# A change to a kernel

A Trainium2 kernel in raw Bass. Each change is traced through the code before it is run; then its result is given, and at the end why.

## The inputs

From the reference program:

~~~python
D_MODEL = 1024
BATCH = 1
SEQ = 256
DEPTH = 2
CHUNK = 64
Q_BLOCK = 128
NORM_EPS = 1e-6
RWKV_HEADS = 8
RWKV_HEAD_DIM = 64
RWKV_WIDTH = RWKV_HEADS * RWKV_HEAD_DIM
DECAY_LORA = 64
ICLR_LORA = 64
GATE_LORA = 128
DECAY_SCALE = math.exp(-0.5)
LNX_EPS = 64e-5
MLA_HEADS = 8
Q_LORA = 384
KV_LORA = 256
QK_NOPE = 64
QK_ROPE = 32
V_HEAD = 64
ROPE_THETA = 10000.0
D_FF = 2816
N_EXPERTS = 8
TOP_K = 2
D_FF_EXPERT = 3584
N_DENSE = (DEPTH + 1) // 2
N_MOE = DEPTH // 2
SHIFT_SIZES = (RWKV_WIDTH, RWKV_WIDTH, RWKV_WIDTH, DECAY_LORA, ICLR_LORA, GATE_LORA)
REST_SIZES = (Q_LORA, KV_LORA, QK_ROPE, D_MODEL, D_MODEL)
SHIFT_WIDTH = sum(SHIFT_SIZES)
IN_WIDTH = SHIFT_WIDTH + sum(REST_SIZES)
HEAD_DIM = 64
A_HEADS = 8
IDX_HEADS = 4
IDX_DIM = 64
TOPK_MAX = 256
B_HEADS = 4
B_VDIM = 2 * HEAD_DIM
D_A = A_HEADS * HEAD_DIM
D_B = B_HEADS * B_VDIM
FFN_HIDDEN = -(-8 * D_MODEL // (3 * 256)) * 256
EPS = 1e-6
DENSE_Q_BLOCK = 128
SPARSE_Q_BLOCK = 32
POS_OFFSET_MAX = 4096
def setup_inputs(seed=0):
    out = dict(first_inputs(seed))
    for name, value in second_inputs(seed + 1).items():
        if name != "x":
            out[name + "_2"] = value
    return out
def setup_inputs(seed=0):
    import zlib
    import numpy as np
    out = dict(_drawn_inputs(seed))
    spreads = {}
    factors = {'a0': 3.275,
     'k_k': 4.222,
     'lnx_g': 3.534,
     'lnx_b': 4.752,
     'q_norm': 7.506,
     'kv_norm': 3.501,
     'router_b': 3.096,
     'a_q_norm_2': 8.0,
     'a_k_norm_2': 8.0,
     'idx_k_norm_2': 3.684,
     'b_q_norm_2': 4.416,
     'b_k_norm_2': 4.991,
     'b_subln_2': 3.488}
    for name, (base, spread) in spreads.items():
        noise = np.random.default_rng([zlib.crc32(name.encode()), seed]).standard_normal(out[name].shape)
        drawn = base * np.exp(spread * noise) if base else spread * noise
        out[name] = __import__('jax').numpy.asarray(drawn.astype(out[name].dtype))
    for name, factor in factors.items():
        out[name] = (out[name] * factor).astype(out[name].dtype)
    return out
~~~

## The kernel

This version passes the check below. Parts that the changes do not touch are left out, as marked.

~~~python
import math
from contextlib import ExitStack
import numpy as np
import concourse.bass as bass
import concourse.mybir as mybir
F32 = mybir.dt.float32
I32 = mybir.dt.int32
ALU = mybir.AluOpType
ACT = mybir.ActivationFunctionType
AX = mybir.AxisListType
P = 128
T = 256
TT = T // P
D = 1024
KD = D // P
# ... lines 16 to 36 left out
NJ = 6
# ... lines 38 to 162 left out
        self.before, self.per = list(self.done), per
# ... lines 164 to 167 left out
def build(nc, A, out):
    ctx = ExitStack()
    with ctx:
        def sb(name, shape, dt=F32):
            return ctx.enter_context(nc.sbuf_tensor(name, shape, dt))
        def sem(name):
            return ctx.enter_context(nc.semaphore(name))
# ... lines 175 to 178 left out
        ones = sb("ones", [P, P])
# ... lines 180 to 187 left out
        mod = sb("mod", [P, 24])
# ... lines 189 to 199 left out
        bank = [ctx.enter_context(nc.psum_tensor(f"bank{i}", [P, 512], F32)) for i in range(NB)]
        accum = ctx.enter_context(nc.psum_tensor("accum", [P, KD, T], F32))
        area = [b[:, :] for b in bank] + [accum[:, 2 * i:2 * i + 2, :].rearrange("p j t -> p (j t)") for i in range(4)]
# ... lines 203 to 206 left out
        dve_step, act_step = sem("dve_step"), sem("act_step")
        silu_ready = sem("silu_ready")
        acc_full = sem("acc_full")
# ... lines 210 to 249 left out
        x_squared, squares_added = sem("x_squared"), sem("squares_added")
        state_ready = sem("state_ready")
        tanh_w = sem("tanh_w")
        up_in = sem("up_in")
# ... lines 254 to 260 stand in the diff
        def one(name):
            sent[name] = sent.get(name, 0) + 1
            return 1
# ... lines 264 to 267 left out
            def next_of(name, per=1):
                k = heard[who, name] = heard.get((who, name), 0) + per
                return k
            def read_out(key):
                b, k, per = used_banks[key]
                return drained[b], count(k + 1, per)
            def full(key):
                b, k, per = used_banks[key]
                return filled[b], count(k + 1, per)
            def stepped():
                steps[0] += 1
                return steps[0]
            return reg, count, next_of, read_out, full, stepped
        def psum_of(key):
            return area[used_banks[key][0]]
        def reader_of(key):
            return drained[used_banks[key][0]]
# ... lines 285 to 291 left out
        def c(name, lo=0, hi=None):
            a, w = CONST[name]
            return con[:, a + lo:a + (w if hi is None else hi)]
# ... lines 295 to 300 left out
        def col1(l, name, j=0, n=1):
            i = V1[name] + j
            return pv[:, l, i:i + n]
# ... lines 304 to 331 left out
        sq = h
# ... lines 333 to 347 left out
        wide_at = y_at + NJ * D
# ... lines 349 to 352 left out
        pick_out = sh[:, 6:12, :]
# ... lines 354 to 357 left out
        hid_e = sg[:, 0:12, :].rearrange("p (j b) t -> p j (b t)", j=NJ)
        copies = [sg[:, 12:16, :].rearrange("p (b m) t -> p b (m t)", b=2), up]
        def hidT(j, lo, hi):
            return h[:, 2 * j:2 * j + 2, :].rearrange("p m t -> p (m t)")[:, lo:hi] if j < 4 else \
                qa[:, 2 * j - 8:2 * j - 6, :].rearrange("p m t -> p (m t)")[:, lo:hi]
# ... lines 363 to 369 left out
        def y_of(j):
            return W4[:, y_at + j * D:y_at + (j + 1) * D]
# ... lines 372 to 383 left out
        xg, sqg = tiles(18, 8), sg[:, 0:8, :]
        picked, placed, unpicked = words(16), words(16), words(16)
        keys, ranks, ids, key_of, left, most, more, need = (words(8) for _ in range(8))
        upto, before, base, nth_at, nth_rank = (words(8) for _ in range(5))
# ... lines 388 to 408 left out
        def _(pe):
# ... lines 410 to 412 left out
            def mm(o, lhsT, rhs, start=True, stop=True, last=False, skip=False):
                ins = nc.tensor.matmul(o, lhsT, rhs, start=start, stop=stop, skip_group_check=skip)
                if wide_release and not last:
                    ins.then_inc(wide_used[wide_release.pop(0)], 1)
                elif release and not last:
                    ins.then_inc(ring_used[release.pop(0)], 1)
                return ins
            def take(key):
                b, k, per = used_banks[key] = banks.next()
                if k or per:
                    pe.wait_ge(drained[b], count(k, per))
                return bank[b], filled[b]
# ... lines 425 to 446 left out
            def piece(kc, n=None):
# ... lines 448 to 450 left out
                return s, (lambda k0, lo, hi: ring[:, s, k0 * n + lo:k0 * n + hi])
# ... lines 452 to 455 left out
            def sumsq(tag, groups, src=sq, take=take):
                pe.wait_ge(squared, next_of("squared"))
                for g, js in enumerate(groups):
                    t, f = take(tag + (g,))
                    contract(t[:, 0:T], len(js), lambda k: ones[:, :], lambda k: src[:, js[k], :]).then_inc(f, 1)
# ... lines 461 to 465 left out
            def mod_piece(l, i, q):
                s, w = piece(8)
                for k in range(KD):
                    g = 32 * (k % 4)
                    ins = mm(accum[g:g + 32, mod_at[l, i], :], cpad[:, k, 11 - q:43 - q], w(k, 0, 256),
                             q == 0 and k < 4, q == 11 and k >= 4, last=q == 11 and k == KD - 1, skip=True)
# ... lines 472 to 474 left out
            def mod_columns(l, i, at=None):
                at = mod_at[l, i] + 1 if at is None else at
                pe.wait_ge(mod_copied, next_of("mod_copied"))
                for m in range(2):
                    ins = mm(accum[:, at, 12 * m:12 * m + 12], mod_rows[l, i][:, m * P:(m + 1) * P],
                             c("pick_q"), last=True, skip=True)
                ins.then_inc(mod_full, 1)
            def attention(tag, q_of, k_of, v_of, rows, take_scores, beside=None):
# ... lines 483 to 500 left out
                for hd in range(n):
# ... lines 502 to 514 left out
                    mm(o, v_of(hd, 0), pT[:, hd % 2, 0:T], True, False, last=True, skip=True)
                    mm(t[rows(hd), P:T], v_of(hd, 1), pT[:, hd % 2, T:T + P], False, True, last=True,
                       skip=True).then_inc(f, 1)
            def first_norm_sums(tag):
                place = []
                def pair(p):
# ... lines 521 to 523 left out
                    pe.wait_ge(x_squared, next_of("x_squared"))
                    for k in (2 * p, 2 * p + 1):
                        ins = mm(t[:, 0:T], ones[:, :], sq[:, k, :], k == 0, k == KD - 1, last=k == KD - 1)
                    if p == 3:
                        ins.then_inc(f, 1)
                return pair
            def zeroed_columns(key, take=take):
                t, f = take(key)
                mm(t[:, 0:TT], zeros, con[:, 0:TT], True, False, skip=True)
                return t, f
            def column_sums(t, k, src, by, final=False):
                for a in range(TT):
                    ins = mm(t[:, a:a + 1], src[:, k, a * P:(a + 1) * P], by, False, final, last=final, skip=True)
                return ins
# ... lines 538 to 543 left out
            def norm_sums(tag, take=take, single=False):
                def pair(p):
# ... lines 546 to 548 left out
                    one_ = ones[:, 0:1]
                    if single:
                        pe.wait_ge(squares_added, next_of("squares_added"))
                        column_sums(t, 0, sq, one_)
                        pe.wait_ge(x_squared, next_of("x_squared", 4))
                        column_sums(t, 6, sq, one_)
                        pe.wait_ge(x_squared, next_of("x_squared"))
                    else:
                        pe.wait_ge(squares_added, next_of("squares_added"))
                        column_sums(t, 0, sq, one_)
                        column_sums(t, 1, sq, one_)
                        pe.wait_ge(x_squared, next_of("x_squared", 3))
                        column_sums(t, 4, sq, one_)
# ... lines 562 to 567 stand in the diff
            def two_norm_sums():
                def pair(p):
# ... lines 570 to 584 stand in the diff
                return pair
            def normed_h(k):
                pe.wait_ge(h_ready, next_of("h_ready"))
# ... lines 588 to 597 left out
            def project(tag, kt, src, pair=None):
                n = 2048 // kt
                for q in range(D // n):
                    s, w = piece(kt)
                    for m in range(n // P):
# ... lines 603 to 605 left out
                        if pair and at in (2, 4, 6):
                            pair(at // 2 - 1)
                    release.append(s)
                if pair:
                    pair(3)
# ... lines 611 to 622 left out
            def ffn_down(key, b):
                s2, w2 = piece(2)
                for k in range(2):
                    pe.wait_ge(*read_out(key + (k,)))
                    for m in range(KD):
                        mm(accum[:, m, :], w2(k, m * P, m * P + P), hid[:, b, k, :], False, False,
                           last=(k == 1 and m == KD - 1), skip=True)
                release.append(s2)
            def ffn_last(key, b, pair):
                s2, w2 = piece(2)
                for k in range(2):
                    pe.wait_ge(*read_out(key + (k,)))
# ... lines 635 to 642 stand in the diff
                release.append(s2)
                for p in (2, 3) if pair else ():
                    pair(p)
            def fold_mods():
                t, f = take(("mods",))
                pe.wait_ge(mod_used[23 % 3], 8)
                for n in range(24):
                    w, q = divmod(n, 12)
                    g = 32 * (q % 4)
                    ins = mm(t[g:g + 32, w * T:(w + 1) * T], cpad[:, KD, 11 - q:43 - q], mod_part[:, n, :], q < 4, q >= 8,
                             last=True, skip=True)
                ins.then_inc(f, 1)
            def folded_columns():
                pe.wait_ge(*read_out(("mods",)))
                t, f = take(("mod_columns",))
                for w in range(2):
                    for m in range(2):
                        ins = mm(t[:, 24 * w + 12 * m:24 * w + 12 * m + 12], mods_rows[:, w * T + m * P:w * T + (m + 1) * P],
                                 c("pick_q"), last=True, skip=True)
                ins.then_inc(f, 1)
            def ffn(key, rows, pair):
                n, mods = FF // FW, key == ("ffn", 0)
                for i in range(n):
# ... lines 666 to 670 left out
                    for b in range(0 if i else 4):
                        mm(accum[:, 2 * b:2 * b + 2, :].rearrange("p m t -> p (m t)"), zeros, con[:, 0:512],
                           True, False, skip=True)
# ... lines 674 to 677 left out
                ffn_last(key + (n - 1,), (n - 1) % 2, pair)
# ... lines 679 to 684 left out
            def turn_picks(n):
                t, f = take_at(("picks", n), 4 + n % 2)
                for j in range(2):
                    for a in range(TT):
                        at = (2 * n + j) * P
                        ins = nc.tensor.transpose(t[:, j * T + a * P:j * T + (a + 1) * P], pick_in[:, a, at:at + P], ident)
                ins.then_inc(f, 1)
            def combine(m):
                for j in range(NJ):
                    ins = mm(accum[:, m, :], y_of(j)[:, m * P:(m + 1) * P], pick_out[:, j, :], j == 0, j == NJ - 1,
                             last=j == NJ - 1, skip=True)
                return ins
            def experts(norm):
                for a in range(TT):
                    for g in range(2):
# ... lines 700 to 711 left out
                mm(t[:, 0:4], ones[0:64, :], small[0:64, 0:4], last=True).then_inc(f, 1)
# ... lines 713 to 716 left out
                mm(t[:, 8:16], ones[:, :], router["sel"](0), False, True, last=True)
                mm(t[:, 16:24], ones[:, :], router["sel"](0), True, False, last=True)
                mm(t[:, 16:24], ones[:, :], router["sel"](1), False, True, last=True).then_inc(f, 1)
# ... lines 720 to 726 left out
                way = [pe.value_load(place_ids[0:1, EXPERTS + q:EXPERTS + q + 1], min_val=0, max_val=EXPERTS - 1)
                       for q in range(NJ)]
                pe.wait_ge(grouped, next_of("grouped"))
                def gather_dynamic(k):
                    t, f = take_at(("dynamic", k), 4 + k % 2)
                    contract(t[:, 0:NJ * STRIP].rearrange("p (j i) -> p j i", i=STRIP), TT,
                             lambda a: h_nat[:, a, k * P:(k + 1) * P], lambda a: first_slots(pick_in[:, a, :]))
                    contract(t[:, NJ * STRIP:NDYN * STRIP], TT,
                             lambda a: h_nat[:, a, k * P:(k + 1) * P], lambda a: pick_in[:, a, LATE:]).then_inc(f, 1)
                gather_dynamic(0)
                def weights(n, s):
# ... lines 738 to 741 left out
                    if q < NJ:
                        return w[:, bass.ds(way[q] * WAYS, WAYS)]
                    return copies[n % 2][:, q - SPARE, :]
                for n, (kind, i, k) in enumerate(PIECES):
# ... lines 746 to 752 left out
                    for j in range(NJ):
                        key = ("e" + kind, i, j) if kind != "d" else ("ed", i, k // 4, j)
                        if first:
                            if kind == "d" and k == 0:
                                if i == CHUNKS_E - 1:
                                    for m in range(j + 1 if j else 0, min(j + 2, NJ)):
# ... lines 759 to 762 left out
                        for c4 in range(4):
# ... lines 764 to 768 left out
                            ins = mm(o[r, 0:WAYS], tokens, weights(n, s), first, last, last=last and c4 == 3, skip=True)
# ... lines 770 to 781 left out
                for j in range(NJ):
                    pe.wait_ge(*read_out(("ed", CHUNKS_E - 1, 0, j)))
                for m in range(KD):
                    if m == 4:
# ... lines 786 to 792 stand in the diff
                norm(3)
            pe.wait_ge(ident_in, next_of("ident_in", 16))
            pe.wait_ge(c_in, next_of("c_in", 16))
            t, f = take(("c",))
# ... lines 797 to 823 left out
            for l in range(2):
                rest_at, mods_at, held = [0], [0], [None]
                def rest_tile():
# ... lines 827 to 832 left out
                    lo, M, at = tile
                    t, f = take_upper(("in", l, at))
                    contract(t[0:M, 0:T], KD, lambda k: w(k, lo, lo + M), lambda k: h[:, k, :]).then_inc(f, 1)
# ... lines 836 to 856 left out
                for _, n, ms in B1_PIECES:
                    s, w = piece(8, n)
                    for lo, M, at in ms:
                        t, f = take(("in", l, at))
                        contract(t[0:M, 0:T], KD, lambda k: w(k, lo, lo + M),
                                 lambda k: h[:, k, :] if i else normed_h(k)).then_inc(f, 1)
                        if lo:
# ... lines 864 to 947 left out
                for ch in range(NCH):
# ... lines 949 to 973 left out
                    for hd in range(HEADS):
# ... lines 975 to 977 left out
                        mm(o, Bn[rc, a, hc], U[rc, a, hc], True, False, last=True, skip=True)
                        ins = mm(o, Kn[rc, a, hc], Vn[rc, a, hc], False, True, last=True, skip=True)
# ... lines 980 to 984 left out
                for a in range(TT):
                    ts = [take(("yl", l, 2 * a + cp)) for cp in range(2)]
                    for hd in range(HEADS):
# ... lines 988 to 991 left out
                        for cp, rc in halves:
                            mm(ts[cp][0][r, at], U[rc, a, hc], RB4[a][rc, i, :], True, False, last=True, skip=True)
                        for cp, rc in halves:
                            ins = mm(ts[cp][0][r, at], Vn[rc, a, hc], RK4[a][rc, i, :], False, True, last=True, skip=True)
# ... lines 996 to 1023 left out
                for i in range(4):
                    t, f = take(("kn_", l, i))
                    for k in range(2):
                        for half in range(2):
                            at = (2 * i + half) * P
                            ins = mm(t[64 * half:64 * half + 64, 0:T], w(k, at, at + 64), qa[:, 3 + k, :], k == 0, k == 1,
                                     last=k == 1, skip=True)
# ... lines 1031 to 1057 left out
                else:
                    pe.wait_ge(router_in, next_of("router_in", 32))
                    t, f = take(("logit_parts",))
                    for k in range(KD):
                        r = slice(STRIP * (k % 4), STRIP * (k % 4 + 1))
# ... lines 1063 to 1069 stand in the diff
                    pe.wait_ge(squared, next_of("squared"))
                    sums(("hn", l, g), blk, n, sq2, take_beside)
                def head_turns(i):
# ... lines 1073 to 1106 left out
                def gate_tiles(tag, hd):
                    for m in GATES_AT[tag][hd + 1]:
# ... lines 1109 to 1112 left out
                        lo = m % 2 * P
                        contract(t[:, 0:T], KD, lambda k: w(k, lo, lo + P), lambda k: h[:, k, :]).then_inc(f, 1)
# ... lines 1115 to 1118 left out
                def beside_a(hd):
                    gate_tiles("A", hd)
                    if hd == 0:
                        pe.wait_ge(squared, next_of("squared"))
                        sums(("yb2", l), ones[:, :], 4, sq2, take_beside)
                for _, n, kind in B2_PIECES:
# ... lines 1125 to 1137 left out
                    elif kind == "idx":
                        t, f = take(("tr", l, 10))
                        for k in range(KD):
                            for half in range(2):
                                ins = mm(t[64 * half:64 * half + 64, 0:T], w(k, 0, 64), h[:, k, :], k == 0, k == KD - 1,
                                         last=k == KD - 1, skip=True)
# ... lines 1144 to 1176 left out
                pe.wait_ge(*read_out(("A", l, "o", 7)))
                project(("ua", l), 4, oA2)
                pe.wait_ge(merged, next_of("merged"))
# ... lines 1180 to 1186 stand in the diff
                    t, f = take(("out", a, g))
                    for i in range(4):
                        ins = nc.tensor.transpose(t[:, i * P:(i + 1) * P], x[:, g * 4 + i, a * P:(a + 1) * P], ident)
                    ins.then_inc(f, 1)
        @block.scalar
        def _(act):
            reg, count, next_of, read_out, full, stepped = counts_of("act")
            def fn(o, i, f, **kw):
                return nc.scalar.activation(o, i, f, **kw)
            def square_pair(p):
                fn(sq[:, 2 * p:2 * p + 2, :], x[:, 2 * p:2 * p + 2, :], ACT.Square).then_inc(x_squared, one("x_squared"))
# ... lines 1198 to 1218 left out
            def table_of_roots():
                fn(ncol[:, 9:10], ones[:, 0:1], ACT.Sqrt)
            def projected_squares(name, l):
# ... lines 1222 to 1226 left out
                for k in (6, 7):
                    act.wait_ge(*read_out((name, l, k)))
# ... lines 1229 to 1237 stand in the diff
                    fn(h[:, j, :], h[:, j, :], ACT.Identity, bias=shifts[:, j:j + 1]).then_inc(h_ready, one("h_ready"))
            def attention(tag, beside=None):
# ... lines 1240 to 1303 left out
            def mod_copy(l, i):
                act.wait_ge(mod_summed, next_of("mod_summed"))
                fn(mod_rows[l, i], accum[:, mod_at[l, i], :], ACT.Copy).then_inc(mod_copied, one("mod_copied"))
# ... lines 1307 to 1316 left out
            for l in range(2):
# ... lines 1318 to 1326 left out
                shift_h(mod[:, 0:8])
# ... lines 1328 to 1347 left out
                def lora():
                    for j in range(RJ):
                        act.wait_ge(*full(("w", l, j)))
                        nc.scalar.activation(dec[:, j, :], psum_of(("w", l, j))[:, 0:T], ACT.Sigmoid, bias=col1(l, "w0", j)
                                             ).then_inc(reader_of(("w", l, j)), 1)
                    for j in range(RJ):
                        act.wait_ge(*full(("a", l, j)))
                        nc.scalar.activation(icl[:, j, :], psum_of(("a", l, j))[:, 0:T], ACT.Sigmoid, bias=col1(l, "a0", j)
# ... lines 1356 to 1360 left out
                for i, m in enumerate([at for _, _, ms in B1_PIECES for _, _, at in ms]):
# ... lines 1362 to 1370 left out
                    elif i == 6:
# ... lines 1372 to 1374 left out
                        fn(sqk[:, :, :], kk[:, :, :], ACT.Square).then_inc(squared, one("squared"))
# ... lines 1376 to 1411 left out
                for ch in range(NCH):
# ... lines 1413 to 1424 left out
                    if ch == 1:
                        act.wait_ge(*read_out(("in", l, 18)))
                        fn(sqa[:, :, :], qa[:, 0:5, :], ACT.Square).then_inc(squared, one("squared"))
# ... lines 1428 to 1437 left out
                fn(ysq[:, :, :], yT[:, :, :], ACT.Square).then_inc(squared, one("squared"))
# ... lines 1439 to 1457 left out
                shift_h(mod[:, 0:8])
# ... lines 1459 to 1461 left out
                else:
# ... lines 1463 to 1481 left out
                    for k in range(KD):
                        t = psum_of(("dynamic", k))
                        act.wait_ge(*full(("dynamic", k)))
                        fn(first_slots(hgT[:, k, :]), t[:, 0:NJ * STRIP].rearrange("p (j i) -> p j i", i=STRIP), ACT.Copy)
                        fn(hgT[:, k, LATE:], t[:, NJ * STRIP:NDYN * STRIP], ACT.Copy).then_inc(reader_of(("dynamic", k)), 1)
                    act.wait_ge(weighted, next_of("weighted"))
                    for kind, i in PHASES:
                        if kind == "g":
                            for j in range(NJ if i else 0):
                                act.wait_ge(*full(("eht", i - 1, j)))
                                fn(hidT(j, 0, FE), psum_of(("eht", i - 1, j)), ACT.Copy).then_inc(reader_of(("eht", i - 1, j)), 1)
                            for j in range(NJ):
                                act.wait_ge(*full(("eg", i, j)))
                                fn(hid_e[:, j, :], psum_of(("eg", i, j)), ACT.Silu).then_inc(reader_of(("eg", i, j)), 1)
                            if not i:
                                for q in range(3):
                                    act.wait_ge(*full(("picks", q)))
                                    fn(pick_out[:, 2 * q:2 * q + 2, :], psum_of(("picks", q)).rearrange("p (j t) -> p j t", t=T),
                                       ACT.Copy).then_inc(reader_of(("picks", q)), 1)
                    for j in range(NJ):
                        act.wait_ge(*full(("eht", CHUNKS_E - 1, j)))
                        fn(hidT(j, 0, FE), psum_of(("eht", CHUNKS_E - 1, j)), ACT.Copy).then_inc(reader_of(("eht", CHUNKS_E - 1, j)), 1)
# ... lines 1504 to 1513 stand in the diff
                if l:
                    column_roots(("m1", l, 0), 0)
                def head_squares(i):
                    g, n = HN_GROUPS[i]
                    fn(sq2[:, 0:n, :], qk[:, g:g + n, :], ACT.Square).then_inc(squared, one("squared"))
# ... lines 1519 to 1607 left out
                fn(sq2[:, :, :], oB2[:, :, :], ACT.Square).then_inc(squared, one("squared"))
# ... lines 1609 to 1614 left out
            next_of("x_ready", 4)
# ... lines 1616 to 1626 left out
        def _(dve):
# ... lines 1628 to 1630 left out
            def tt(o, a, b, op):
                return V.tensor_tensor(o, a, b, op)
            def ts(o, a, s1, s2=None, op0=ALU.mult, op1=ALU.add):
                return V.tensor_scalar(o, a, s1, s2, op0, op1) if s2 is not None else V.tensor_scalar(o, a, s1, None, op0)
            def stt(o, a, s, b, op0, op1):
                return V.scalar_tensor_tensor(out=o, in0=a, scalar=s, in1=b, op0=op0, op1=op1)
# ... lines 1637 to 1653 left out
            def full_norm(key, dst, gains, done, name, first=False):
# ... lines 1655 to 1659 left out
                for j in range(KD):
                    stt(dst[:, j, :], x[:, j, :], gains[:, j:j + 1], by, MUL, MUL).then_inc(done, one(name))
                if not first:
                    rows_read(key)
            def add_squares(p, both=False, more=1, until=2):
                tiles = [sq, sqg] if both else [sq]
                if p == 0 or p > until:
                    return
                dve.wait_ge(x_squared, next_of("x_squared", len(tiles) * (2 if p == 1 else 1)))
                for t in tiles:
# ... lines 1670 to 1676 stand in the diff
                if p == 2:
                    for t in tiles:
                        ins = tt(t[:, 0, :], t[:, 0, :], t[:, 1, :], ADD)
                    ins.then_inc(squares_added, one("squares_added"))
                    next_of("x_squared", more * len(tiles))
            def mod_sum(dst, l, i, first=0, last=12, nth=None, at=None):
                dve.wait_ge(mod_full, nth or mod_nth[l, i])
                at = mod_at[l, i] + 1 if at is None else at
                halves = accum[:, at, 0:24].rearrange("p (m q) -> p q m", m=2)[:, first:last, :]
                tt(dst[:, 2 * first:2 * last].rearrange("p (q m) -> p q m", m=2), halves,
                   col1(l, f"ada_b{i}", 2 * first, 2 * (last - first)).rearrange("p (q m) -> p q m", m=2), ADD
                   ).then_inc(dve_step, 1)
                dve.wait_ge(dve_step, stepped())
            def modulation(l, i):
                if l and not i:
                    V.tensor_copy(mod[:, :], mod_next[:, :]).then_inc(dve_step, 1)
                    dve.wait_ge(dve_step, stepped())
                elif l:
                    V.tensor_copy(mod[:, :], mod_last[:, :]).then_inc(dve_step, 1)
                    dve.wait_ge(dve_step, stepped())
                elif i:
                    mod_sum(mod, l, i)
                else:
                    mod_sum(mod, 0, 0, 0, MOD_NOW, 1, 3)
                stt(gain[:, :], mod[:, 8:16], 1.0, col1(l, ("norm_mix", "norm_ffn")[i], 0, 8), ADD, MUL
                    ).then_inc(dve_step, 1)
                dve.wait_ge(dve_step, stepped())
            def attention(tag, lam=None, beside=None):
                sm, pb, pT, oT, mask, scale, n, comps = attention_plan(tag)
                def scaled(u):
# ... lines 1707 to 1709 left out
                    stt(sm[:, b, :], t[:, 0:384], scale, mask, MUL, ADD).then_inc(reader_of(tag + ("s", u)), 1)
# ... lines 1711 to 1715 left out
                def normed(u):
# ... lines 1717 to 1722 left out
                    if comps == 2 and u % 2:
# ... lines 1724 to 1726 left out
                        stt(p0[:, 0:P], p[:, 0:P], r[:, 0:1], p0[:, 0:P], MUL, ADD)
                        stt(p0[:, P:3 * P], p[:, P:3 * P], r[:, 1:2], p0[:, P:3 * P], MUL, ADD).then_inc(probs, one("probs"))
# ... lines 1729 to 1761 left out
            def part_of_mod(n):
                b = n % 3
                dve.wait_ge(mod_loaded[b], (n // 3 + 1) * 16)
                for k in range(KD):
                    w, by, to = mod_in[b][:, k * T:(k + 1) * T], cpad[:, k, 11:12], mod_part[:, n, :]
                    ins = stt(to, w, by, to, MUL, ADD) if k else ts(to, w, by)
# ... lines 1768 to 1771 left out
            def folded_sums():
                dve.wait_ge(*full(("mod_columns",)))
                t = psum_of(("mod_columns",))
                for w, dst in enumerate((mod_next, mod_last)):
                    ins = tt(dst[:, :].rearrange("p (q m) -> p q m", m=2),
                             t[:, 24 * w:24 * w + 24].rearrange("p (m q) -> p q m", m=2),
                             col1(1, f"ada_b{w}", 0, 24).rearrange("p (q m) -> p q m", m=2), ADD)
# ... lines 1779 to 1796 left out
            def add_y(i, n):
                for j in range(NJ):
                    dve.wait_ge(*full(("ed", i, n, j)))
                    t, y = psum_of(("ed", i, n, j)), y_of(j)[:, n * 512:(n + 1) * 512]
# ... lines 1801 to 1820 left out
            def on_picks(a, static, dyn, own, op):
# ... lines 1822 to 1829 left out
                tt(dst, dst if own else over(c("row"), NJ), each(dyn[:, a, 0:NJ], STRIP), op)
                dst = pick_in[:, a, LATE:].rearrange("p (s i) -> p s i", i=STRIP)
                return tt(dst, dst if own else over(c("row"), 3), each(dyn[:, a, NJ:NDYN], STRIP), op)
            def route():
                index = c("index")
                ts(unpicked, picked, -UNSEL, UNSEL + 1.0, MUL, ADD).then_inc(selected, one("selected"))
                dve.wait_ge(selected, sent["selected"])
# ... lines 1837 to 1859 left out
                dve.wait_ge(grouped, sent["grouped"])
# ... lines 1861 to 1905 left out
            dve.wait_ge(cpad_zeroed, sent["cpad_zeroed"])
# ... lines 1907 to 1909 left out
            def rotary_angles():
# ... lines 1911 to 1914 left out
                for b in range(2):
                    for k, (add_turn, add_angle) in enumerate(((0.25, math.pi / 2), (0.0, 0.0))):
# ... lines 1917 to 1926 left out
                        stt(o, n_, -TWO_PI_HI, o, MUL, ADD).then_inc(dve_step, 1)
                        dve.wait_ge(dve_step, stepped())
                        stt(o, n_, -(TWO_PI - TWO_PI_HI), o, MUL, ADD).then_inc(dve_step, 1)
# ... lines 1930 to 1943 left out
            for l in range(2):
# ... lines 1945 to 1954 left out
                dve.wait_ge(scaled_h, sent["scaled_h"])
# ... lines 1956 to 1992 left out
                stt(k_, bon[:, :, :], 1.0, k_, ADD, MUL).then_inc(dve_step, 1)
# ... lines 1994 to 2011 left out
                dve.wait_ge(values_ready, sent["values_ready"])
# ... lines 2013 to 2062 left out
                def latent_norms():
                    inverse_root([("qa", l, 0), ("qa", l, 1)], rs, 2)
                    for j in range(5):
                        g = col1(l, "q_norm", j) if j < 3 else col1(l, "kv_norm", j - 3)
                        ins = stt(qa[:, j, :], qa[:, j, :], g, rs[:, j // 3, :], MUL, MUL)
                    ins.then_inc(qnormed, one("qnormed"))
                for ch in range(NCH):
# ... lines 2070 to 2077 left out
                    dve.wait_ge(state_ready, sent["state_ready"])
# ... lines 2079 to 2094 left out
                for g in range(2):
# ... lines 2096 to 2098 left out
                    stt(y, t[:, 0:512].rearrange("p (j t) -> p j t", t=T), -1.0 / 64, y, MUL, ADD).then_inc(reader_of(("ymean", l, g)), 1)
# ... lines 2100 to 2120 left out
                def gated_tiles(ms):
                    for m in ms:
# ... lines 2123 to 2125 left out
                def beside_head(hd):
                    if hd == 0:
# ... lines 2128 to 2130 left out
                        for j in range(RJ):
                            ins = ts(yT[:, j, :], yT[:, j, :], col1(l, "lnx_g", j), col1(l, "lnx_b", j))
# ... lines 2133 to 2151 left out
                for m in range(KD):
                    dve.wait_ge(*full(("wo", l, m)))
                    t = psum_of(("wo", l, m))
                    stt(x[:, m, :], t[:, 0:T], mod[:, 16 + m:17 + m], x[:, m, :], MUL, ADD).then_inc(reader_of(("wo", l, m)), 1)
                    if m in (4, 6):
                        add_squares(m // 2 - 1, more=2)
# ... lines 2158 to 2163 left out
                else:
# ... lines 2165 to 2187 left out
                    stt(tied, nth_tied, 2.0, tied, ALU.is_le, MUL).then_inc(dve_step, 1)
# ... lines 2189 to 2192 left out
                    for kind, i in PHASES:
                        if kind == "u":
                            for j in range(NJ):
                                dve.wait_ge(*full(("eu", i, j)))
                                dve.wait_ge(*read_out(("eg", i, j)))
                                tt(hid_e[:, j, :], psum_of(("eu", i, j)), hid_e[:, j, :], MUL).then_inc(reader_of(("eu", i, j)), 1)
# ... lines 2199 to 2217 stand in the diff
                    full_norm(("m1", l, 0), h, col2(l, "attn_norm", 0, 8), h_ready, "h_ready")
                else:
                    inverse_columns(("m1", 0, 0))
                    inverse_columns(("nf", 0), 4)
                    by = rows_of(("m1", 0, 0))
                    for j in range(KD):
                        stt(h[:, j, :], xg[:, j, :], col2(0, "attn_norm", j), by, MUL, MUL
# ... lines 2225 to 2227 left out
                    for j in range(KD):
                        ins = tt(x[:, j, :], xg[:, j, :], by, MUL)
# ... lines 2230 to 2238 left out
                def selection_scores(lo, hi, a):
                    s = sc[:, lo:hi]
                    ts(s, rl[:, 0, lo:hi], iwt[:, a, 0:1]).then_inc(dve_step, 1)
                    dve.wait_ge(dve_step, stepped())
                    for hd in range(1, 4):
                        stt(s, rl[:, hd, lo:hi], iwt[:, a, hd:hd + 1], s, MUL, ADD).then_inc(dve_step, 1)
                        dve.wait_ge(dve_step, stepped())
                    tt(s, s, c("causal", lo, hi), ADD).then_inc(dve_step, 1)
                    dve.wait_ge(dve_step, stepped())
                    V.tensor_copy(wk[:, lo:hi], s).then_inc(dve_step, 1)
                    dve.wait_ge(dve_step, stepped())
                m8 = small[:, 48:56]
                def selection_rounds(lo, hi, first, last):
                    for r in range(first, last):
                        V.max(m8, wk[:, lo:hi]).then_inc(dve_step, 1)
                        dve.wait_ge(dve_step, stepped())
                        if r < K_SEL // 8 - 1:
                            V.match_replace(wk[:, lo:hi], m8, wk[:, lo:hi], GONE).then_inc(dve_step, 1)
                            dve.wait_ge(dve_step, stepped())
                def selection_pick(lo, hi):
                    pick(sc[:, lo:hi], m8[:, 7:8], K_SEL, gt[:, lo:hi], eq[:, lo:hi], cs_[:, lo:hi], 28)
# ... lines 2260 to 2277 left out
                for part, (g, n) in enumerate(HN_GROUPS):
                    dve.wait_ge(rooted, next_of("rooted"))
                    for i in range(g, g + n):
                        name = ("a_q_norm" if i < 4 else "a_k_norm" if i < 8 else None if i < 10 else "idx_k_norm"
                                if i == 10 else "b_q_norm" if i < 15 else "b_k_norm")
                        if name:
                            ins = stt(qk[:, i, :], qk[:, i, :], col2(l, name), rs2[:, i - g, :], MUL, MUL)
                    ins.then_inc(headscaled, one("headscaled"))
                    dve.wait_ge(headscaled, sent["headscaled"])
# ... lines 2287 to 2306 left out
                def beside_a(hd):
                    if hd == 4:
# ... lines 2309 to 2311 left out
                        for j in range(4):
                            ins = stt(oB2[:, j, :], oB2[:, j, :], small[:, 10:11], rs2[:, j, :], MUL, MUL)
# ... lines 2314 to 2331 left out
                for m in range(KD):
                    dve.wait_ge(*full(("wo2", l, m)))
                    t = psum_of(("wo2", l, m))
                    tt(x[:, m, :], t[:, 0:T], x[:, m, :], ADD).then_inc(reader_of(("wo2", l, m)), 1)
                    if m in (4, 6):
                        add_squares(m // 2 - 1, more=2)
# ... lines 2338 to 2349 stand in the diff
            reg, count, next_of, read_out, full, stepped = counts_of("sp")
            slots, wide_until = Turns(SLOTS), {}
# ... lines 2352 to 2434 left out
        def _(pool):
# ... lines 2436 to 2442 left out
            for l in range(2):
# ... lines 2444 to 2450 left out
                vector_in(l, V1["norm_final"], tiled(A["norm_final"]))
# ... lines 2452 to 2481 left out
        for (who, name), k in heard.items():
            assert k == sent.get(name, k), (who, name, k, sent.get(name))
_INS = ['x', 'c', 'positions', 'ada_w', 'ada_b', 'norm_mix', 'norm_ffn', 'norm_final', 'w_in', 'tshift_mu', 'w0',
# ... lines 2485 to 2504 left out
~~~

## The check

Each version is built for the chip and then run in the instruction-level simulator with its race detector on. The run must end, and the outputs must be finite and agree with the reference within bounds. A version can fail by a data race, a semaphore race, a deadlock, NaN or inf, wrong values, a read of memory that it has not written, or a refusal by the build. The simulator fills memory that was never written with NaN and refuses most reads of bytes that still belong to an earlier tile. The race detector takes semaphore waits and drains, with what follows from them, as order. Queue order serves between TensorE's matmuls and transposes, except in the row-tile case below; on another engine it does not order a compute instruction's write after an earlier compute instruction's read, whatever the distance. It also counts as data races, when nothing orders them, two engines on one PSUM bank and 32-partition quadrant, reads included; two matmuls from different row tiles of one tiling mode into one bank and quadrant; and two Pool instructions in which different Q7 cores both read or both write the same 16 partitions, the cores being counted from each operand's start partition. A wait on an engine's compute instruction covers its earlier compute instructions. Most reads of SBUF or PSUM bytes last written under another tensor's name are refused, padding included.

## Change 1, to the kernel above

~~~diff
--- before.py
+++ after.py
@@ -254,7 +254,7 @@
         vectors_in, vectors_first = sem("vectors_in"), sem("vectors_first")
         vectors_zeroed = sem("vectors_zeroed")
         x_in = sem("x_in")
-        x_ready = sem("x_ready")
+        x_ready, x_added = sem("x_ready"), sem("x_added")
         yg_ready = sem("yg_ready")
         ysub = sem("ysub")
         sent, heard, used_banks = {}, {}, {}
@@ -562,6 +562,7 @@
                         column_sums(t, 5, sq, one_)
                         pe.wait_ge(x_squared, next_of("x_squared"))
                         column_sums(t, 6, sq, one_)
+                        pe.wait_ge(x_squared, next_of("x_squared"))
                     column_sums(t, 7, sq, one_, True).then_inc(f, 1)
                     norm_rows(tag, 2, take)
                 return pair
@@ -570,15 +571,14 @@
                     if p < 3:
                         return
                     (t0, f0), (t1, f1) = zeroed_columns(("nf", 0)), zeroed_columns(("m1", 0, 0))
-                    pe.wait_ge(x_squared, next_of("x_squared", 8))
-                    for k in (6, 7, 0):
-                        if k == 0:
-                            pe.wait_ge(squares_added, next_of("squares_added"))
+                    pe.wait_ge(squares_added, next_of("squares_added"))
+                    for k, squares in ((0, 6), (6, 2), (7, 2)):
+                        pe.wait_ge(x_squared, next_of("x_squared", squares))
                         column_sums(t1, k, sq, c("eps", 0, 1))
-                        ins = column_sums(t1, k, sqg, ones[:, 0:1], k == 0)
+                        ins = column_sums(t1, k, sqg, ones[:, 0:1], k == 7)
                     ins.then_inc(f1, 1)
-                    for k in (6, 7, 0):
-                        ins = column_sums(t0, k, sq, ones[:, 0:1], k == 0)
+                    for k in (0, 6, 7):
+                        ins = column_sums(t0, k, sq, ones[:, 0:1], k == 7)
                     ins.then_inc(f0, 1)
                     norm_rows(("m1", 0), 2)
                     norm_rows(("nf",), 6)
@@ -635,8 +635,8 @@
                 for m in range(KD):
                     for k in range(2):
                         ins = mm(accum[:, m, :], w2(k, m * P, m * P + P), hid[:, b, k, :], False, k == 1,
-                                 last=(k == 1 and m == KD - 1), skip=True)
-                    if m % 2:
+                                 last=(k == 1 and m >= KD - 2), skip=True)
+                    if m % 2 or pair and m == 6:
                         ins.then_inc(acc_full, one("acc_full"))
                     if pair and m > 4 and m % 2:
                         pair(m // 2 - 2)
@@ -786,7 +786,7 @@
                         for j in range(NJ):
                             pe.wait_ge(*read_out(("ed", CHUNKS_E - 1, 1, j)))
                     ins = combine(m)
-                    if m % 2:
+                    if m % 2 or m == 6:
                         ins.then_inc(acc_full, one("acc_full"))
                     if m in (3, 5, 7):
                         norm(m // 2 - 1)
@@ -1063,7 +1063,7 @@
                         ins = mm(t[r, 0:T], rt[:, k * STRIP:(k + 1) * STRIP], normed_h(k), k < 4, k >= 4, last=True, skip=True)
                     ins.then_inc(f, 1)
                     experts(two_norm_sums())
-                pe.wait_ge(x_ready, next_of("x_ready", 4))
+                pe.wait_ge(x_ready, next_of("x_ready", 5))
             for l in range(2):
                 def head_sums(i):
                     g, n = HN_GROUPS[i]
@@ -1180,7 +1180,7 @@
                 project(("wo2", l), 8, mrg2, norm_sums(("m2", l), take_beside, True))
                 ffn(("ffn2", l), ("m2", l, "rows"), norm_sums(("m1", 1)) if l == 0 else None)
                 if l == 0:
-                    pe.wait_ge(x_ready, next_of("x_ready", 4))
+                    pe.wait_ge(x_ready, next_of("x_ready", 5))
             for g in range(2):
                 pe.wait_ge(x_ready, next_of("x_ready", 2))
                 for a in range(TT):
@@ -1229,9 +1229,12 @@
                     fn(sq[:, k, :], x[:, k, :], ACT.Square).then_inc(x_squared, one("x_squared"))
             def x_squares():
                 table_of_roots()
-                for p in range(4):
+                for p in range(3):
                     act.wait_ge(x_ready, next_of("x_ready"))
                     square_pair(p)
+                for k in (6, 7):
+                    act.wait_ge(x_ready, next_of("x_ready"))
+                    fn(sq[:, k, :], x[:, k, :], ACT.Square).then_inc(x_squared, one("x_squared"))
             def shift_h(shifts):
                 for j in range(KD):
                     act.wait_ge(scaled_h, next_of("scaled_h"))
@@ -1504,10 +1507,15 @@
                 if l == 0:
                     x_squares()
             table_of_roots()
-            for p in range(4):
+            for p in range(3):
                 act.wait_ge(x_ready, next_of("x_ready"))
                 square_pair(p)
                 fn(sqg[:, 2 * p:2 * p + 2, :], xg[:, 2 * p:2 * p + 2, :], ACT.Square).then_inc(x_squared, one("x_squared"))
+            for k in (6, 7):
+                act.wait_ge(x_added, next_of("x_added"))
+                fn(sq[:, k, :], x[:, k, :], ACT.Square).then_inc(x_squared, one("x_squared"))
+                act.wait_ge(x_ready, next_of("x_ready"))
+                fn(sqg[:, k, :], xg[:, k, :], ACT.Square).then_inc(x_squared, one("x_squared"))
             column_roots(("m1", 0, 0), 0, 2)
             column_roots(("nf", 0), 4)
             for l in range(2):
@@ -1670,7 +1678,7 @@
                     ins = tt(t[:, 0:2, :], t[:, 0:2, :], t[:, 2 * p:2 * p + 2, :], ADD)
                 if until == 1:
                     ins.then_inc(squares_added, one("squares_added"))
-                    next_of("x_squared", 2)
+                    next_of("x_squared", 3)
                     return
                 ins.then_inc(dve_step, 1)
                 dve.wait_ge(dve_step, stepped())
@@ -2199,19 +2207,22 @@
                         elif kind == "d":
                             for n in range(2):
                                 add_y(i, n)
-                for m in range(KD):
-                    if m % 2 == 0:
-                        dve.wait_ge(acc_full, next_of("acc_full"))
-                    ins = stt(x[:, m, :], accum[:, m, :], mod[:, 16 + m:17 + m], x[:, m, :], MUL, ADD)
-                    if m % 2 and l:
-                        ins.then_inc(dve_step, 1)
-                        dve.wait_ge(dve_step, stepped())
-                        for j in (m - 1, m):
-                            ins = ts(xg[:, j, :], x[:, j, :], col1(0, "norm_final", j))
-                    if m % 2:
-                        ins.then_inc(x_ready, one("x_ready"))
-                    if m in (5, 7):
-                        add_squares(m // 2 - 1, l == 1, until=1 + l)
+                for ms in ((0, 1), (2, 3), (4, 5), (6,), (7,)):
+                    dve.wait_ge(acc_full, next_of("acc_full"))
+                    for m in ms:
+                        ins = stt(x[:, m, :], accum[:, m, :], mod[:, 16 + m:17 + m], x[:, m, :], MUL, ADD)
+                    if l:
+                        if len(ms) == 1:
+                            ins.then_inc(x_added, one("x_added"))
+                            dve.wait_ge(x_added, sent["x_added"])
+                        else:
+                            ins.then_inc(dve_step, 1)
+                            dve.wait_ge(dve_step, stepped())
+                        for m in ms:
+                            ins = ts(xg[:, m, :], x[:, m, :], col1(0, "norm_final", m))
+                    ins.then_inc(x_ready, one("x_ready"))
+                    if m == 5 or l and m == 6:
+                        add_squares(1 if m == 5 else 2, l == 1, 2, 1 + l)
                 dve.wait_ge(x_ready, sent["x_ready"])
             for l in range(2):
                 if l:
@@ -2338,12 +2349,11 @@
                 dve.wait_ge(*read_out(("wo2", l, 7)))
                 full_norm(("m2", l, 0), h, col2(l, "ffn_norm", 0, 8), h_ready, "h_ready")
                 ffn(("ffn2", l))
-                for p in range(4):
+                for lo, hi in ((0, 2), (2, 4), (4, 6), (6, 7), (7, 8)) if l == 0 else ((0, 2), (2, 4), (4, 6), (6, 8)):
                     dve.wait_ge(acc_full, next_of("acc_full"))
-                    tt(x[:, 2 * p:2 * p + 2, :], x[:, 2 * p:2 * p + 2, :], accum[:, 2 * p:2 * p + 2, :], ADD
-                       ).then_inc(x_ready, one("x_ready"))
-                    if l == 0 and p > 1:
-                        add_squares(p - 1, until=1)
+                    tt(x[:, lo:hi, :], x[:, lo:hi, :], accum[:, lo:hi, :], ADD).then_inc(x_ready, one("x_ready"))
+                    if l == 0 and hi == 6:
+                        add_squares(1, until=1)
                 dve.wait_ge(x_ready, sent["x_ready"])
         @block.sync
         def _(sp_):
~~~

### Trace

1. The hunks in order.
   - Semaphore `x_added` is new.
   - `norm_sums` (non-single branch): one more `x_squared` wait before column 7.
   - `two_norm_sums`: `squares_added` first, then tiles (0, 6, 7) with `x_squared` steps 6, 2, 2; the stop flag moves to k == 7.
   - `ffn_last`: `last` covers m = 6 and 7; with `pair`, `acc_full` is also raised after m = 6.
   - Expert combine: `acc_full` is also raised after m = 6.
   - PE's two `x_ready` waits: 4 becomes 5.
   - `x_squares` and the inline ScalarE loop: three pairs, then tiles 6 and 7 singly; the inline loop reads x after `x_added` and xg after `x_ready`.
   - `add_squares`: 3 instead of 2 remaining squares at `until == 1`.
   - DVE residual loop: groups (0,1), (2,3), (4,5), (6,), (7,), one `acc_full` wait each.
   - `ffn2` on DVE: the same split for l == 0, four pairs for l == 1.

2. `x_ready` counts. The residual loop raises it once per group: 5. `x_squares` hears 3 + 2 = 5, and the inline loop also hears 5. PE hears 5. For `ffn2` with l = 0 the ranges give 5 increments and PE waits 5. For l = 1 there are 4 ranges; PE waits 2 twice, and ScalarE closes with `next_of("x_ready", 4)`. Balanced.

3. `x_squared` counts, non-single case. ScalarE raises 3 + 2 = 5. PE hears 3, then 1 before column 6, then 1 before column 7: 5. DVE hears 2 in `add_squares(1)` and then books 3: 5. Value 3 means tiles 0 to 5 are squared, value 4 tile 6, value 5 tile 7. Each column sum has the increment it needs.

4. `x_squared` counts, two-norm case. The pairs raise 2 each: 6. Tile 6 raises 2 (sq, sqg) and tile 7 raises 2: 10. PE hears 6 + 2 + 2 = 10. DVE in `add_squares(1, True)` hears 4, in `add_squares(2, True)` hears 2, then books `more * len(tiles)` = 2 * 2 = 4: 10. At value 8 both sq[6] and sqg[6] are written, which is what k = 6 reads. Closed by `for k, squares in ((0, 6), (6, 2), (7, 2))`.

5. Can this hang? At m = 6 DVE waits for `x_squared` = 6 before it treats m = 7. ScalarE needs only the third `x_ready`, raised after group (4, 5), to reach 6. PE does not wait on DVE between m = 5 and m = 7 in the printed lines. No cycle appears. PE reads folded tile 0 after `squares_added`, which DVE raises after its second fold.

6. `x_added`. DVE raises it for m = 6 and for m = 7 with l = 1, and waits on `sent["x_added"]`, 1 then 2. ScalarE hears 1 then 2. The following `ts` reads x[6] and writes xg[6] while ScalarE reads x[6] and writes sq[6]: both only read x. ScalarE reads xg[6] after `x_ready`. Clean.

7. `acc_full` counts. With `pair`, `ffn_last` raises after m = 1, 3, 5, 6, 7: 5. DVE's `ffn2` for l = 0 waits 5 times. With pair None (l = 1) it raises 4 and DVE waits 4. The expert combine raises 5 and the residual loop waits 5. The call of `ffn` for the first dense layer is left out, so its `pair` is not checked. Widening `last` keeps a release increment off the m = 6 instruction that now carries `acc_full`.

8. What does the fourth `acc_full` allow? The layout is `accum` = [P, KD, T] F32, one m being 256 * 4 = 1024 bytes. Two m values fill 2048 bytes, which the Trainium skill's PSUM page gives as one bank. The line `area = ... accum[:, 2 * i:2 * i + 2, :]` treats each such pair as one bank-sized area beside the 512-column `bank` tensors. So m = 0,1 / 2,3 / 4,5 / 6,7 each occupy one bank, and tiles 6 and 7 share the last. This rests on `accum` starting at a bank boundary, which its use as four of those areas implies.

9. `ffn_last` by hand, with `pair` given.
   - m = 1: raise to 1. PE goes on to bank 1 while DVE reads bank 0: different banks.
   - m = 3: raise to 2, the same kind of step.
   - m = 5: raise to 3, then `pair(0)`. DVE reads bank 2 while PE writes m = 6 in bank 3: different.
   - m = 6: raise to 4. The next trip starts at once: `mm(accum[:, 7, :], ...)` for k = 0 and 1. The pair call needs `m > 4 and m % 2`, false at m = 6, so no `pe.wait_ge` stands between. The `read_out` waits are all ahead of the loop.
   
   DVE, past `acc_full` = base + 4, issues `tt(x[:, 6:7, :], x[:, 6:7, :], accum[:, 6:7, :], ADD)`. It reads bank 3 in all four quadrants while PE may be writing `accum[:, 7, :]` in bank 3, all four quadrants.

10. Does anything order those two? PE's m = 7 matmuls wait for nothing from DVE. DVE's read of tile 6 waits for the m = 6 increment only. The m = 7 increment is the fifth, heard for range (7, 8). The columns are disjoint, but the PSUM page says the guard must be by bank and quadrant, not by address, and that a TensorE write against a VectorE read at disjoint columns raises `PSUM_COLLISION`. The check counts it as a data race. The old code raised `acc_full` only after odd m, so each bank was complete before DVE touched it.

11. The expert path. `combine(6)` raises the fourth `acc_full`; `norm` runs only at m in (3, 5, 7) and the `read_out` wait belongs to m == 4. `combine(7)` writes bank 3 straight away. DVE's `stt(x[:, 6, :], accum[:, 6, :], ...)` has no order with it. The same fault occurs a second time. The `start` of `combine(7)` clears only bits, so tile 6's data survives; the values are not at issue.

12. Weighing. The semaphore totals balance, no hang is found, and the operands are legal with slices of the same kind as before. The fault is the unordered pair on the last `accum` bank: TensorE writing tile 7, VectorE reading tile 6. It is missing an order on every schedule, in `ffn2` for l = 0 and in the expert combine, and in the first dense FFN too if its `pair` is given. The forecast is a data race by PSUM bank conflict, met at the first residual add of tile 6 that was released early.

Verdict before the run: it fails with a data race (chance of passing: 4 in 100).

### Result

The version failed with a data race.

~~~text
PsumBankConflict: PSUM bank conflict (core 0): DVE READ(accum) and the earlier PE WRITE(accum) both use PSUM bank 7, partitions 0-31, and nothing orders them: the earlier instruction is PE instruction #2233 and engine DVE is only synchronized with PE instructions through #2231.
Prior Instruction I-2747 :  PE Matmult out=[dt.float32@accum_set+1792:[[2048, 128], [1, 256]]] in=[dt.float32@w4_set+256:[[20480, 128], [1, 256]], dt.float32@ring_set+3968:[[12288, 128], [1, 128]]] start_tensor_calc=False stop_tensor_calc=True tile_size=(128, 128) tile_position=(0, 0)  update:S[acc_full]++1
Current Instruction I-15703 : DVE TensorScalarPtr wait:S[acc_full]>=4 out=[dt.float32@x_set+1536:[[2048, 128], [1, 256]]] in=[dt.float32@accum_set+1536:[[2048, 128], [1, 256]], dt.float32@mod_set+22:[[24, 128], [1, 1]], dt.float32@x_set+1536:[[2048, 128], [1, 256]]] op0=AluOpType.mult reverse0=False op1=AluOpType.add reverse1=False apply_transpose=False is_tensor_scalar_addr=False is_scalar_tensor_tensor=True is_tensor_tensor_scan=False negate_second_output=False  update:S[x_ready]++1
~~~

## Trying a fix

Steps 9 to 11 found it. In the message, PE Matmult I-2747 (#2233) writes tile 7 at accum offset 1792; DVE I-15703, cleared through #2231 by acc_full>=4, reads tile 6 at 1536, in bank 7. Both early raises must move behind tile 7.

~~~diff
--- before.py
+++ after.py
@@ -637,5 +637,5 @@
                         ins = mm(accum[:, m, :], w2(k, m * P, m * P + P), hid[:, b, k, :], False, k == 1,
                                  last=(k == 1 and m >= KD - 2), skip=True)
-                    if m % 2 or pair and m == 6:
+                    if m % 2:
                         ins.then_inc(acc_full, one("acc_full"))
                     if pair and m > 4 and m % 2:
@@ -787,5 +787,5 @@
                             pe.wait_ge(*read_out(("ed", CHUNKS_E - 1, 1, j)))
                     ins = combine(m)
-                    if m % 2 or m == 6:
+                    if m % 2:
                         ins.then_inc(acc_full, one("acc_full"))
                     if m in (3, 5, 7):
@@ -2209,5 +2209,6 @@
                                 add_y(i, n)
                 for ms in ((0, 1), (2, 3), (4, 5), (6,), (7,)):
-                    dve.wait_ge(acc_full, next_of("acc_full"))
+                    if ms != (7,):
+                        dve.wait_ge(acc_full, next_of("acc_full"))
                     for m in ms:
                         ins = stt(x[:, m, :], accum[:, m, :], mod[:, 16 + m:17 + m], x[:, m, :], MUL, ADD)
@@ -2351,5 +2352,6 @@
                 ffn(("ffn2", l))
                 for lo, hi in ((0, 2), (2, 4), (4, 6), (6, 7), (7, 8)) if l == 0 else ((0, 2), (2, 4), (4, 6), (6, 8)):
-                    dve.wait_ge(acc_full, next_of("acc_full"))
+                    if lo < 7:
+                        dve.wait_ge(acc_full, next_of("acc_full"))
                     tt(x[:, lo:hi, :], x[:, lo:hi, :], accum[:, lo:hi, :], ADD).then_inc(x_ready, one("x_ready"))
                     if l == 0 and hi == 6:
~~~

PE now raises acc_full four times per phase, the last after m = 7, and DVE waits four times, so both reads of the last bank follow its final matmul. Tiles 6 and 7 keep their separate adds, x_ready and squares. The remaining risk is a fault later in the split squares that the first one hid; the x_squared, x_ready and x_added totals recount evenly, so this weighs little. Chance of passing: 90 in 100.

The patched version passed the check.

The pass confirms that ordering tile 6's reads after tile 7's matmuls removes the conflict and that the split counts balance; it was not run on a chip. It cures the fault, but gives up overlapping the tile 6 add with tile 7's matmuls. "Both early raises must move behind tile 7" is too strong: PE could instead wait, between tiles 6 and 7, until DVE's add of tile 6 is done. No run tested the `ffn_last` and combine hunks apart.

## Why change 1 failed

The deciding rule, in the check and the Trainium skill's PSUM page, is order by bank and quadrant, not by address. Before the change, `if m % 2` finished each bank before its release.

A chip can be harmed wherever the two accesses overlap in time: the page measures a TensorE write against a VectorE read as `PSUM_COLLISION`, status 1004, disjoint columns included, and colliding readers mostly get wrong data.

The trace in hindsight. Steps 8 to 10 decided it: two tiles per bank, an early release after tile 6, and no PE wait before tile 7. Step 7 left open whether the first dense FFN passes `pair`, because that call is left out. The message settles it: its DVE instruction reads `mod`, as only the residual loop's add does among these sites, and raises `x_ready` directly, and its PE partner reads `ring` weights, so this is the l = 0 residual add, the site met first. Steps 9 and 11 found the same unordered pair in `ffn2` for l = 0 and in the expert combine. Neither was reported in the failed run, and the patched version has neither. Step 8 assumed that `accum` starts on a bank boundary; the shared bank in the message agrees. The `x_ready`, `x_squared` and `x_added` totals of steps 2 to 6 stand unchanged in the patched version, whose pass bears them out. Step 7's five `acc_full` raises became four, so its totals were not run to the end as written, and the wider `last` in `ffn_last` stayed though tile 6 no longer carries an `acc_full` increment.

To carry over. When a release to another engine is moved earlier within a PSUM accumulator, work out which tiles share a 2 KiB bank. Then check that the producer writes nothing more to that bank, in the 32-partition quadrants that are read, before the reader is done, even at disjoint columns.
